# A change to a kernel

A Trainium2 kernel in raw Bass. Each change is traced through the code before it is run; then its result is given, and at the end why.

## The inputs

From the reference program:

~~~python
D_MODEL = 1024
BATCH = 1
SEQ = 256
DEPTH = 2
GRID_W = 64
CTX_LEN = 256
EPS = 1e-6
ROPE_BASE = 10000.0
ATTN_BLOCK = 128
A_HEADS = 4
A_DK = 128
A_DV = 128
A_WIDTH = A_HEADS * A_DK
HGRN_CHUNK = 16
B_HEADS = 4
B_HALF = 64
B_DV = 2 * B_HALF
B_WIDTH = B_HEADS * B_DV
EVEN_IN = 5 * A_WIDTH + 3 * B_WIDTH
C_HEADS = 16
C_KV_HEADS = 4
C_HEAD_DIM = 64
C_WINDOW = 128
ODD_IN = (C_HEADS + 2 * C_KV_HEADS) * C_HEAD_DIM
N_EXPERTS = 16
N_GROUPS = 4
EXPERTS_PER_GROUP = N_EXPERTS // N_GROUPS
TOP_K = 2
D_EXPERT = 1024
MOE_BLOCK = 128
N_EVEN = (DEPTH + 1) // 2
N_ODD = DEPTH // 2
F32 = jnp.float32
DEPTH_2 = 1
F_GROUP_W = 128
F_WIDTH = D_MODEL // 2
F_GROUPS = F_WIDTH // F_GROUP_W
D_INNER = (3 * D_MODEL) // 2
SSD_HEAD_DIM = 64
SSD_HEADS = D_INNER // SSD_HEAD_DIM
SSD_GROUPS = 4
D_STATE = 128
CONV_W = 3
CHUNK = 128
CONV_CH = D_INNER + 2 * SSD_GROUPS * D_STATE
N_BRANCH = 2
P_IN = F_WIDTH + D_INNER + CONV_CH + 2 * SSD_HEADS + N_BRANCH * D_MODEL
EC_FACTOR = 2
def setup_inputs(seed=0):
    out = dict(first_inputs(seed))
    for name, value in second_inputs(seed + 1).items():
        if name != "x":
            out[name + "_2"] = value
    return out
def setup_inputs(seed=0):
    import zlib
    import numpy as np
    out = dict(_drawn_inputs(seed))
    spreads = {}
    factors = {'hgrn_lb_logits': 3.872,
     'hgrn_onorm_g': 3.215,
     'swa_sink': 8.0,
     'norm_ffn_post_2': 4.029,
     'd_skip_2': 2.953}
    for name, (base, spread) in spreads.items():
        noise = np.random.default_rng([zlib.crc32(name.encode()), seed]).standard_normal(out[name].shape)
        drawn = base * np.exp(spread * noise) if base else spread * noise
        out[name] = __import__('jax').numpy.asarray(drawn.astype(out[name].dtype))
    for name, factor in factors.items():
        out[name] = (out[name] * factor).astype(out[name].dtype)
    return out
~~~

## The kernel

This version passes the check below. Parts that the changes do not touch are left out, as marked.

~~~python
import math
import numpy as np
import concourse.bass as bass
from concourse import mybir
P = 128
D = 1024
NS = 5
SLOT = 8 * 512
F32 = mybir.dt.float32
U32 = mybir.dt.uint32
I32 = mybir.dt.int32
F32R = mybir.dt.float32r
# ... lines 13 to 17 left out
XROWS = 23 * P
C_ID, C_LE, C_LT, C_GE, C_COS, C_SIN, C_ROT, C_NF, C_NB = 0, 128, 256, 384, 512, 768, 1024, 1152, 1280
C_IOTA, C_ONE, C_EX, C_GW, C_REP, C_SUM = 1408, 1440, 1441, 1457, 1461, 1473
C_KEEP = 1489
# ... lines 22 to 76 left out
        self.sem, self.base, self.step = sem, base, step
    def __call__(self, n):
        return self.sem, self.base + self.step * (n + 1)
class Signals:
    def __init__(self, nc):
        self.nc, self.idle, self.made = nc, {}, 0
    def new(self, name, by, step=1):
        idle = self.idle.setdefault(by, [])
        if idle:
            sem, base = idle.pop(0)
        else:
            self.made += 1
            sem, base = self.nc.alloc_semaphore(f"{name}_{self.made}"), 0
        sig = Sig(sem, base, step)
        sig.by = by
        return sig
    def retire(self, total, *sigs):
        for s in sigs:
            self.idle[s.by].append((s.sem, s.base + s.step * total))
class Steps:
    def __init__(self, eng, sem):
        self.eng, self.sem, self.n = eng, sem, 0
    def add(self, ins):
        ins.then_inc(self.sem, 1)
        self.n += 1
    @property
    def now(self):
        return self.sem, self.n
    def settle(self, ins):
        self.add(ins)
        self.eng.wait_ge(self.sem, self.n)
class Pieces:
    def __init__(self):
        self.rows, self.at = [], {}
        self.slot, self.use, self.prev, self.order, self.count = [], [], [], [], {"pe": 0, "dve": 0}
    def add(self, key, src, by, k=8, width=512):
        self.at[key] = len(self.rows)
# ... lines 114 to 135 left out
def program(nc, I, out):
    pe, dve, act, pool, sp = nc.tensor, nc.vector, nc.scalar, nc.gpsimd, nc.sync
    S = Signals(nc)
    vs = Steps(dve, nc.alloc_semaphore("vector_step"))
    gs = Steps(pool, nc.alloc_semaphore("gpsimd_step"))
    met = {e: Steps(e, nc.alloc_semaphore(f"{n}_met")) for e, n in ((pe, "tensor"), (dve, "vector"), (act, "scalar"))}
    def meet(eng):
        mine = met[eng]
        mine.add(eng.drain())
        for e, s in met.items():
            if e is not eng:
                eng.wait_ge(s.sem, mine.n)
# ... lines 148 to 152 left out
    def tile(name, words, at, dt=F32, parts=P):
        placed[0] += 1
        return nc.alloc_sbuf_tensor_at(f"{name}_{placed[0]}", [parts, words], dt, offset=low + 4 * at)[:, :]
    top = [0]
# ... lines 157 to 160 left out
    ring_t = fixed("ring", NS * SLOT)
    X0 = top[0]
    X = fixed("X", 4 * D).rearrange("p (c d) -> p c d", c=4)
    MOD = fixed("MOD", D, parts=12)
    KC = fixed("KC", C_KEEP + 7)[:, 0:C_KEEP]
    ones = fixed("ones", P)
    CT = fixed("CT", 32)
    CP0 = top[0]
# ... lines 169 to 174 stand in the diff
    A0 = top[0]
    ROOM = 22360
    ident = KC[:, C_ID:C_ID + P]
    PS = nc.alloc_psum_tensor("PS", [P, 4096], F32)[:, :]
    def bank(i, n=1):
        return PS[:, i * 512:(i + n) * 512]
    def room(name, words, at, dt=F32, parts=P):
        assert at + words <= ROOM, (name, at + words)
        return tile(name, words, A0 + at, dt, parts)
    def chunked(a, c):
        return a.rearrange("p (c n) -> p c n", c=c)
# ... lines 186 to 189 left out
    def ready_table(func):
        n = readied[0]
        readied[0] += 1
        act.activation(column(1856 + n, 1), ones[:, 0:1], func)
    XP = nc.dram_tensor("XP", [XROWS, D], F32).ap()
    YP = nc.dram_tensor("YP", [XROWS, D], F32).ap()
    M0 = nc.dram_tensor("M0", [12, D], F32).ap()
    M1 = nc.dram_tensor("M1", [12, D], F32).ap()
    M2 = nc.dram_tensor("M2", [12, D], F32).ap()
    HD = nc.dram_tensor("HD", [P, 8 * 512], F32).ap()
    def mm(o, l, r, start, stop, **kw):
        return pe.matmul(o, l, r, start=start, stop=stop, **kw)
    W = Pieces()
# ... lines 203 to 205 left out
    moe = {"g": I["moe_w_gate"], "u": I["moe_w_up"], "d": I["moe_w_down"]}
# ... lines 207 to 210 left out
    PAIRS = (("g", 0), ("g", 1), ("u", 0), ("u", 1), ("d", 0), ("d", 1))
# ... lines 212 to 239 left out
    end1 = len(W.rows)
# ... lines 241 to 261 left out
                for h in range(2):
                    for e in (e0, e0 + 1):
                        W.add((2, e, m, h), cols(last_experts[m][0, e], 0, k0=512 * h, k=4, width=D), "pe", k=4, width=D)
    end2 = len(W.rows)
# ... lines 266 to 271 stand in the diff
    cut_high = S.new("cut_high", "act")
    cut_low = S.new("cut_low", "dve")
    unit_done = S.new("unit_done", "pe")
    wide_slots = {}
    def piece(key):
        n = W.at[key]
        s, (_, _, k, width) = W.slot[n], W.rows[n]
        a = ring_t[:, s * SLOT:(s + 1) * SLOT] if s < NS else wide_slots[s]
        return chunked(a[:, 0:k * width], k), n
# ... lines 281 to 285 left out
    def landed(n):
        return landed_sems[W.slot[n]], 16 * (W.use[n] + 1)
    def consumed(n):
        return used(W.order[n])
# ... lines 290 to 307 left out
    def sync_pieces(start, end):
        for n in range(start, end):
            src, by, k, width = W.rows[n]
            before = W.prev[n]
            if before is not None and W.rows[before][1] == "pe":
                sp.wait_ge(*consumed(before))
            elif before is not None:
                sp.wait_ge(*cut_low(last_unit[before]))
            dst, _ = piece(next_key[n])
            sp.dma_start(dst, src).then_inc(landed(n)[0], 16)
    next_key = {n: key for key, n in W.at.items()}
    class Cut:
# ... lines 320 to 323 left out
        def weights(self, i):
            if self.source:
                return self.source(i)
            return piece_unit(*units[self.first + i])
        def through(self, i):
            return self.done(self.first + i)
        def scalar(self, i):
            if i >= self.n:
                return
            w, there = self.weights(i)
            act.wait_ge(*there)
            if i >= len(self.bufs):
                act.wait_ge(*self.done(self.first + i - len(self.bufs)))
            act.copy(self.bufs[i % len(self.bufs)][0], w).then_inc(self.high.sem, 1)
        def vector(self, i):
            if i >= self.n:
                return
            w, _ = self.weights(i)
            high, low = self.bufs[i % len(self.bufs)]
            dve.wait_ge(*self.high(self.first + i))
            dve.tensor_tensor(low, w, high.bitcast(F32), ALU.subtract).then_inc(self.low.sem, 1)
        def tensor_T(self, i, outs, parts, q):
# ... lines 346 to 355 left out
            last.then_inc(self.done.sem, 1)
# ... lines 357 to 376 left out
    def two(a):
        return a.rearrange("p (c t) -> p c t", c=2)
    def of_chunk(parts, c):
        return tuple((lambda k, a=a: a[:, k, c * P:(c + 1) * P]) for a in parts)
    def normed(chunks, shift, scale, U, HT, rs, squares, there=(), mod_there=()):
# ... lines 382 to 475 left out
    def small(n):
        small_top[0] += n
        return column(small_top[0] - n, n)
    def to_row(src):
        return src.rearrange("(a b) -> a b", a=1)
    def to_all(src, n):
        return to_row(src).to_broadcast([P, n])
# ... lines 483 to 485 left out
    MODS = []
# ... lines 487 to 501 left out
    mod_out = S.new("mod_out", "act_q", 16)
# ... lines 503 to 507 left out
    def mod_gpsimd(u):
        _, _, bias, gains, _, _, h = MODS[u]
        _, GB, br = mod_tiles(u)
        sl = slice(512 * h, 512 * h + 512)
# ... lines 512 to 519 left out
        for row, g in gains:
            for r in range(2):
                pool.dma_start(GB[row + r:row + r + 1, :], to_row(g)[:, sl]).then_inc(loaded.sem, 16)
    def mod_tensor(u):
        tag, half, _, _, _, js, h = MODS[u]
        sums, _, br = mod_tiles(u)
# ... lines 526 to 547 left out
    def mod_vector(u):
        tag, _, _, _, dst, js, h = MODS[u]
        sums, GB, _ = mod_tiles(u)
        for _ in js:
# ... lines 552 to 559 left out
    def mod_scalar(u):
        _, _, _, _, dst, js, h = MODS[u]
        _, GB, _ = mod_tiles(u)
        for _ in js:
# ... lines 564 to 568 left out
        for _ in g:
# ... lines 570 to 622 left out
    H = chunked(room("H", 4 * D, 0), 4)
# ... lines 624 to 662 left out
        sl = slice(2 * q, 2 * q + 2)
        act.copy(HP[0][:, sl, :], HT[:, sl, :]).then_inc(part_high.sem, 1)
    def part_vector(HT, HP, q):
        sl = slice(2 * q, 2 * q + 2)
# ... lines 667 to 768 left out
    for eng in (pe, act, dve):
# ... lines 770 to 796 left out
        e2, _, ee, kk, qq, _, _, _ = hgrn_tiles[d]
# ... lines 798 to 801 left out
        _, lt, _, _, _, A_, tA, Sf = hgrn_tiles[d]
# ... lines 803 to 827 left out
        for step, c in enumerate(chunk_order(d)):
# ... lines 829 to 858 left out
                    ins.then_inc(R["weighed"].sem, 1)
# ... lines 860 to 891 left out
        _, lt, _, _, _, A_, tA, Sf = hgrn_tiles[d]
# ... lines 893 to 906 left out
        for step, c in enumerate(chunk_order(d)):
# ... lines 908 to 942 left out
        _, lt, _, _, _, A_, tA, Sf = hgrn_tiles[d]
# ... lines 944 to 951 left out
        for step, c in enumerate(chunk_order(d)):
# ... lines 953 to 1006 left out
    def mods(one, us, at=None):
# ... lines 1008 to 1026 left out
    in_turns(hgrn_tensor(0), hgrn_tensor(1), mods(mod_tensor, range(2, 6), at=BESIDE_LEVELS))
    in_turns(hgrn_vector(0), hgrn_vector(1), mods(mod_vector, range(2, 6), at=BESIDE_LEVELS))
    in_turns(hgrn_scalar(0), hgrn_scalar(1), mods(mod_scalar, range(2, 6), at=BESIDE_LEVELS))
    for eng in (pe, act, dve):
# ... lines 1031 to 1080 left out
    for eng in (pe, act, dve):
# ... lines 1082 to 1100 left out
    NZ = XROWS // P
# ... lines 1102 to 1172 left out
        sl = slice(2 * q, 2 * q + 2)
# ... lines 1174 to 1200 left out
    for eng in (pe, act, dve):
# ... lines 1202 to 1326 left out
    for eng in (pe, act, dve):
# ... lines 1328 to 1336 left out
    gate_spread, gate_taken = S.new("gate_spread", "pe"), S.new("gate_taken", "dve")
    added, gained = S.new("added", "dve"), S.new("gained", "dve")
    x_squared = S.new("x_squared", "act")
    cutW = Cut(wo_units, 8, cut_bufs)
    def wo_tensor():
# ... lines 1342 to 1347 left out
        for r in range(2):
# ... lines 1349 to 1352 left out
            last.then_inc(gate_spread.sem, 1)
        for h in range(2):
            if h:
                pe.wait_ge(*gate_taken(1))
            for q in range(4):
                cutW.tensor(4 * h + q, [bank(4 * h + c) for c in allc], [of_chunk(YP_, c) for c in allc], q, q == 0, q == 3)
    def wo_scalar():
        for t in range(8):
            c, j = t // 2, 4 * (t % 2)
            act.wait_ge(*y_turned(t))
            act.copy(YP_[0][:, j:j + 4, c * P:(c + 1) * P], chunked(bank(t), 4)).then_inc(y_high.sem, 1)
        for i in range(8):
            cutW.scalar(i)
        for c in allc:
            act.wait_ge(*gained(4 + c))
            if c:
                act.wait_ge(*x_squared(c - 1))
            act.activation(SQ, X[:, c, :], ACT.Square, accum_out=XS[:, c:c + 1]).then_inc(x_squared.sem, 1)
    def wo_vector():
        for t in range(8):
# ... lines 1373 to 1375 left out
            dve.tensor_tensor(YP_[1][:, j:j + 4, sl], chunked(bank(t), 4), YP_[0][:, j:j + 4, sl].bitcast(F32),
                              ALU.subtract).then_inc(y_low.sem, 1)
        cutW.vector(0)
        cutW.vector(1)
        for r in range(2):
            dve.wait_ge(*gate_spread(r))
            dve.tensor_copy(gate_rows[r], bank(4 + 2 * r, 2)).then_inc(gate_taken.sem, 1)
        for h in range(2):
# ... lines 1384 to 1387 left out
            dve.wait_ge(*gate_taken(1))
            dve.wait_ge(*x_back(1))
            for c in allc:
                k = 4 * h + c
                if k > 1:
                    dve.wait_ge(*gained(k - 2))
                dve.tensor_tensor(branch[c % 2], bank(k), gate_rows[c // 2][:, sl], ALU.mult).then_inc(added.sem, 1)
                dve.wait_ge(*added(k))
                dve.tensor_tensor(X[:, c, sl], X[:, c, sl], branch[c % 2], ALU.add).then_inc(gained.sem, 1)
# ... lines 1397 to 1399 left out
    for eng in (pe, act, dve):
# ... lines 1401 to 1406 left out
    NOVER = 7
    def routed(layer, chunks, BL, zeroed, resume):
        wide = BL == P
        nch = len(chunks)
        N, Gn = 16 * nch, 4 * nch
        start = met[pe].n
        H = chunked(room("H", nch * D, 0), nch)
        HT = chunked(room("HT", nch * D, nch * D), 8)
        small_top[0] = 0
        rb, rw = small(16), small(256)
        rw3 = chunked(rw, 8)
        parts = room("logit_parts", nch * P, 2 * nch * D)
        v3 = lambda a: a.rearrange("p (c e) -> p c e", e=16)
        g4 = lambda a: a.rearrange("p (g e) -> p g e", e=4)
        c4 = lambda a: a.rearrange("p (c g) -> p c g", g=4)
        aff, sel, o1, o2, t1, t2, pos, blk, tt = (small(N) for _ in range(9))
        M = small(N + 16)
# ... lines 1424 to 1429 stand in the diff
        chance, row_turned, row_made = S.new("chances", "act"), S.new("row_turned", "pe"), S.new("row_made", "act")
        chosen, placed_ = S.new("chosen", "dve"), S.new("placed", "dve")
        sent = S.new("sent", "pool_q", 16)
        norm = normed(chunks, 6, 8, H, HT, XS, None)
        def route_gpsimd():
            after_meeting(pool, start)
            pool.memset(rw, 0.0).then_inc(rw_set.sem, 1)
            pool.wait_ge(*rw_set(0))
            pool.dma_start(rw3[:, :, 0:16], I["router_w"].rearrange("(c p) e -> p c e", p=P)).then_inc(rw_in.sem, 16)
# ... lines 1439 to 1448 stand in the diff
                        out=XP[:, :], out_offset=bass.IndirectOffsetOnAxis(ap=DST[:, k * nch + i:k * nch + i + 1], axis=0),
# ... lines 1450 to 1455 stand in the diff
            for k in range(8):
                q = k % 4
                last = mm(bank(0)[32 * q:32 * q + 32, 0:nch * P], rw3[:, k, :], HT[:, k, 0:nch * P], k < 4, k > 3, skip_group_check=True)
            last.then_inc(parts_made.sem, 1)
            for t in range(2 * nch):
                c, g = divmod(t, 2)
                if t == nch // 2:
                    route_sums()
                if t > 5:
                    pe.wait_ge(*row_made(t - 6))
# ... lines 1466 to 1471 stand in the diff
            for j in range(1, nch + 1):
                last = mm(b[:, 16 * j:N + 16], ones, M[:, 0:N + 16 - 16 * j], False, j == nch)
            last.then_inc(counted.sem, 1)
        def route_sums():
# ... lines 1476 to 1479 left out
        def route_scalar():
            def rows(ts):
                for t in ts:
                    c, g = divmod(t, 2)
                    act.wait_ge(*row_turned(t))
                    act.copy(H[:, c, 512 * g:512 * g + 512], bank(2 + t % 6)).then_inc(row_made.sem, 1)
            ready_table(ACT.Sigmoid)
            act.wait_ge(*logits(0))
            act.activation(aff, bank(1)[:, 0:N], ACT.Sigmoid).then_inc(chance.sem, 1)
            rows(range(2 * nch))
        def first_of_max(dst, val, weights, view, k):
# ... lines 1491 to 1494 left out
            vs.settle(dve.tensor_tensor(view(dst), view(dst), red.unsqueeze(2).to_broadcast([P, nch, k]), ALU.is_equal))
        def route_vector():
            for s in norm.ready:
                dve.wait_ge(*s)
            dve.wait_ge(*parts_made(0))
# ... lines 1500 to 1505 stand in the diff
            s4 = g4(sel)
            h2, l2 = hi.rearrange("p (g e) -> p g e", e=2), lo.rearrange("p (g e) -> p g e", e=2)
            vs.settle(dve.tensor_tensor(h2, s4[:, :, 0:2], s4[:, :, 2:4], ALU.max))
# ... lines 1509 to 1514 left out
            first_of_max(gt, gs_, KC[:, C_GW:C_GW + 4], c4, 4)
            vs.settle(dve.tensor_scalar(gt, gt, 1.0, 2 * BIG, ALU.subtract, ALU.mult))
            vs.settle(dve.tensor_tensor(g4(t1), g4(sel), gt.unsqueeze(2).to_broadcast([P, Gn, 4]), ALU.add))
            first_of_max(o1, t1, ew, v3, 16)
# ... lines 1519 to 1524 stand in the diff
            vs.settle(dve.tensor_tensor(den, wk[0], wk[1], ALU.add))
            vs.settle(dve.reciprocal(den, den))
            for k in range(2):
# ... lines 1528 to 1534 stand in the diff
            vs.settle(dve.tensor_tensor_scan(inc, ones[:, 0:16], exc, 0.0, ALU.mult, ALU.add))
            vs.settle(dve.tensor_tensor(exc, inc, exc, ALU.subtract))
            vs.settle(dve.tensor_scalar(blk, pos, float(BL), None, ALU.is_ge))
            for q in (2.0 * BL, 3.0 * BL):
                vs.settle(dve.scalar_tensor_tensor(out=blk, in0=pos, scalar=q, in1=blk, op0=ALU.is_ge, op1=ALU.add))
# ... lines 1540 to 1547 left out
            for k, o in enumerate((o1, o2)):
                vs.settle(dve.tensor_tensor(t2, o, t1, ALU.mult))
                vs.settle(dve.tensor_reduce(rowf[:, k * nch:(k + 1) * nch], v3(t2), AX.X, ALU.add))
            dve.tensor_copy(DST[:, 0:2 * nch], rowf).then_inc(placed_.sem, 1)
            for j in range(NOVER):
                vs.settle(dve.tensor_scalar(t2[:, 0:16], inc, float(j), None, ALU.is_le))
# ... lines 1554 to 1560 stand in the diff
        norm.vector()
        route_tensor()
        route_scalar()
# ... lines 1564 to 1570 stand in the diff
        by8 = lambda a: chunked(a, 8)
        if wide:
            xeT = [[by8(room("xeT", 1024, 2048 * i + 1024 * j, F32R)) for j in range(2)] for i in range(2)]
            hidT = [by8(room("hidT", 1024, 4096 + 1024 * j, F32R)) for j in range(2)]
            bufs = [[room("cut", 1024, 6144 + 2048 * i + 1024 * j, F32R) for j in range(2)] for i in range(4)]
            xe = [room("xe", D, 14336 + D * i) for i in range(2)]
            hid = [room("hid", D, 16384 + D * i) for i in range(2)]
            yo = [room("yo", D, 18432 + D * i) for i in range(2)]
        else:
            xeT = [by8(room("xeT", 512, 512 * i)) for i in range(2)]
            hidT = [by8(room("hidT", 512, 1024 + 512 * i)) for i in range(2)]
            xe = [room("xe", D, 2048 + D * i) for i in range(2)]
            hid = [room("hid", 512, 4096 + 512 * i) for i in range(2)]
            yo = [room("yo", 512, 5120), tile("yo", 512, CP0)]
        order = (("g", 0), ("g", 1), ("u", 0), ("u", 1), ("d", 0), ("d", 1))
        class Blocks:
# ... lines 1587 to 1608 left out
            def __getitem__(self, at):
                m, mt, h = at
# ... lines 1611 to 1616 left out
            def unit(self, i):
                m, j = divmod(i, 24)
                w, there, _ = self[m, "gud"[j // 8], j // 4 % 2]
# ... lines 1620 to 1636 left out
        def wide_turn_scalar(B, t, dst, j):
            act.wait_ge(*B.turned(t))
            act.copy(dst[0][:, j:j + 4, :], chunked(bank(6 + t % 2), 4)).then_inc(B.high.sem, 1)
        def wide_turn_vector(B, t, dst, j):
            dve.wait_ge(*B.high(t))
            dve.tensor_tensor(dst[1][:, j:j + 4, :], chunked(bank(6 + t % 2), 4), dst[0][:, j:j + 4, :].bitcast(F32),
                              ALU.subtract).then_inc(B.low.sem, 1)
# ... lines 1644 to 1653 left out
        def wide_hid_tensor(B, m):
            for h in range(2):
                pe.wait_ge(*B.hidden(2 * m + h))
# ... lines 1657 to 1663 left out
        def wide_product(B, m, mt, ks=range(8)):
# ... lines 1665 to 1672 left out
        def wide_cuts_scalar(B, m, mt, ks=range(8), end=24 * 16):
# ... lines 1674 to 1676 left out
        def wide_cuts_vector(B, m, mt, ks=range(8), end=24 * 16):
# ... lines 1678 to 1800 left out
        def narrow_pair(B, m, mt, T, b):
            for part in range(2):
                w, there, _ = B[m, mt, part]
# ... lines 1804 to 1889 left out
        for eng in (pe, act, dve):
            meet(eng)
        for eng in (pool, sp):
            after_meeting(eng, met[pe].n)
        many = nc.values_load(OE[0:1, 8:9], min_val=0, max_val=NOVER)
# ... lines 1895 to 1941 left out
        for eng in (pe, act, dve):
# ... lines 1943 to 1953 left out
        fg = room("final_g", D, 8192)
        groups = sorted({c // 2 for c in chunks})
        row_in = [S.new(f"row_in_{i}", "pool_q", 16) for i in range(nch)]
        mod_in2 = S.new("mod_next", "pool_q", 16)
        fg_in = S.new("final_in", "pool_q", 16) if layer else None
        gate_spread, scaled = S.new("gate_spread", "pe"), S.new("scaled", "act")
        gained, x_squared = S.new("gained", "dve"), S.new("x_squared", "act")
# ... lines 1961 to 1969 left out
                pool.dma_start(fg, to_all(I["final_norm_g"], D)).then_inc(fg_in.sem, 16)
# ... lines 1971 to 2003 left out
        for eng in (pe, act, dve):
# ... lines 2005 to 2009 left out
    mod_there, _, _ = routed(0, allc, P, xp_zero(2 * NZ - 17), (end0, moe1 + NS))
    HT = chunked(room("HT", 8 * 512, 0), 8)
    H = chunked(room("H", 4 * D, 4096), 4)
# ... lines 2013 to 2102 left out
    for eng in (pe, act, dve):
# ... lines 2104 to 2210 left out
    for eng in (pe, act, dve):
# ... lines 2212 to 2220 left out
    gate_spread, gate_taken = S.new("gate_spread", "pe"), S.new("gate_taken", "dve")
    projected, added, gained = S.new("projected", "pe"), S.new("added", "dve"), S.new("gained", "dve")
    x_squared = S.new("x_squared", "act")
# ... lines 2224 to 2258 left out
    for eng in (pe, act, dve):
# ... lines 2260 to 2279 left out
    mod_there, fg_there, fg = routed(1, xc, 64, None, (end1, moe2))
# ... lines 2281 to 2306 left out
    H = chunked(room("H", 4 * D, 4096), 4)
# ... lines 2308 to 2403 left out
        def silu(i):
            ch = chunk_at(i)
            T = 512 if ch < 16 else 256
            act.wait_ge(*conv_done(i))
            act.activation(conv_dst(ch)[:, 0:T], cv[ch % 4][:, 0:T], ACT.Silu).then_inc(conv_silu.sem, 1)
# ... lines 2409 to 2486 left out
    for eng in (pe, act, dve):
# ... lines 2488 to 2499 left out
    STATES = (("to", 0, 2, True), ("to", 1, 3, True), ("to", 0, 3, False), ("to", 1, 2, False), ("from", 0, 0, True),
              ("from", 1, 1, True), ("to", 0, 0, False), ("to", 1, 1, False), ("from", 0, 1, False), ("from", 1, 0, False))
    weighted, op_made, op_taken = S.new("weighted", "dve"), S.new("op_made", "pe"), S.new("op_taken", "dve")
# ... lines 2503 to 2524 left out
        for k, (_, d, c, _) in enumerate(STATES[0:2]):
# ... lines 2526 to 2537 left out
        def weigh(n):
            _, d, c, _ = STATES[into[n]]
            if n > 1:
                dve.wait_ge(*op_made(into[n - 2]))
            dve.tensor_tensor(heads(XWs[n % 2]), heads(XH[:, c, :]),
                              WS[:, c * 48 + d * 24:c * 48 + d * 24 + 24].unsqueeze(2).to_broadcast([P, 24, 64]),
                              ALU.mult).then_inc(weighted.sem, 1)
# ... lines 2545 to 2575 left out
    for eng in (pe, act, dve):
# ... lines 2577 to 2586 left out
    weighed, y_made, y_added = S.new("weighed", "dve"), S.new("y_made", "pe"), S.new("y_added", "dve")
# ... lines 2588 to 2628 left out
        def weigh(u):
            v = 12 * c + u
            dd, ww = decay[v % 3], WW[v % 3]
            dve.wait_ge(*decay_exped(v))
            if v > 2:
                dve.wait_ge(*y_made(v - 3))
            both = dd.rearrange("p (h d t) -> p h d t", h=2, d=2)
            vs.settle(dve.tensor_tensor(two(ww), both[:, :, 0, :], both[:, :, 1, :], ALU.add))
            dve.tensor_tensor(two(ww), two(ww), CB[:, u // 3 * P:(u // 3 + 1) * P].unsqueeze(1).to_broadcast([P, 2, P]),
                              ALU.mult).then_inc(weighed.sem, 1)
# ... lines 2639 to 2662 left out
    for eng in (pe, act, dve):
# ... lines 2664 to 2697 left out
    m_turned, gate_spread = S.new("m_turned", "pe"), S.new("gate_spread", "pe")
# ... lines 2699 to 2701 left out
    gained, x_squared = S.new("gained", "dve"), S.new("x_squared", "act")
# ... lines 2703 to 2981 left out
    for eng in (pe, act, dve):
# ... lines 2983 to 2989 left out
    rs, rw = small(8), small(256)
# ... lines 2991 to 2995 left out
    H, HT2 = chunked(room("H", 2 * D, 13312), 2), chunked(X[:, 2:4, :].rearrange("p c d -> p (c d)"), 8)
# ... lines 2997 to 3002 left out
    hid = [X[:, 2 + i, :] for i in range(2)]
    hidT = [chunked(room("hidT", D, 13312 + D * i), 8) for i in range(2)]
# ... lines 3005 to 3007 left out
    row_turned, row_made, row_low = S.new("row_turned", "pe"), S.new("row_made", "act"), S.new("row_low", "dve")
    logits, af_turned, pz_turned, xe_made, sw_turned = (S.new(n, "pe") for n in (
        "logits", "affinity_turned", "places_turned", "xe_made", "sw_turned"))
    shifted, af_made, placed_, picked, sw_made = (S.new(n, "dve") for n in (
        "shifted", "affinities", "places", "picked", "sw_made"))
# ... lines 3013 to 3142 left out
    for eng in (pe, act, dve):
# ... lines 3144 to 3149 left out
    silu_, hidden, h_turned, h_taken = S.new("silu", "act"), S.new("hidden", "dve"), S.new("h_turned", "pe"), S.new("h_taken", "dve")
    ye_taken, summed = S.new("ye_taken", "act"), S.new("tokens_summed", "pe")
    gate_spread, gate_taken = S.new("gate_spread", "pe"), S.new("gate_taken", "dve")
# ... lines 3153 to 3261 left out
~~~

## The check

Each version is built for the chip and then run in the instruction-level simulator with its race detector on. The run must end, and the outputs must be finite and agree with the reference within bounds. A version can fail by a data race, a semaphore race, a deadlock, NaN or inf, wrong values, a read of memory that it has not written, or a refusal by the build. The simulator fills memory that was never written with NaN and refuses most reads of bytes that still belong to an earlier tile.

## Change 1, to the kernel above

~~~diff
--- before.py
+++ after.py
@@ -169,6 +169,7 @@
     CP = fixed("CP", 672).rearrange("p (a c n) -> p a c n", a=2, c=8)
     SM = fixed("SM", 2304)
     XS = fixed("XS", 4, room=8)
+    SQ0 = top[0]
     SQ = fixed("SQ", D, mybir.dt.bfloat16, room=D // 2)
     DST = fixed("DST", 8, U32)
     OE = fixed("OE", 16, I32, parts=1)
@@ -266,6 +267,8 @@
     W.place(range(NS), 0, end0)
     W.place(range(NS), end0, end1, extra=(5, 6, 7, 10), first=moe1 + NS)
     W.place(range(3), end1, moe2)
+    for n in range(end1, end1 + 3):
+        W.prev[n] = max(i for i in range(end1) if W.slot[i] == W.slot[n])
     W.place((), moe2, end2, extra=(3, 4, 8, 11, 9), once=(9,), first=moe2 + 3, going=moe2 - 3)
     landed_sems = [nc.alloc_semaphore(f"piece_landed_{n}") for n in range(12)]
     used = S.new("piece_used", "pe")
@@ -1424,6 +1427,16 @@
         hi, lo, mid, gs_, gt = small(2 * Gn), small(2 * Gn), small(Gn), small(Gn), small(Gn)
         red, den, wk, rowf = small(nch), small(nch), [small(nch), small(nch)], small(2 * nch)
         cnt, inc, exc, ew, oe = (small(16) for _ in range(5))
+        oe_made = S.new("oe_made", "dve")
+        if not wide:
+            mod_in2 = S.new("mod_next", "pool_q", 16)
+            reach, share, firsts = small(N), small(N), small(64)
+            picks = [small(2 * 64) for _ in range(2)]
+            shares_T = [small(2 * P) for _ in range(2)]
+            weighted = rw
+            gate_twice = tile("gate_twice", 512, SQ0)
+            picked, bank_read, gate_taken = (S.new(n, "dve") for n in ("picked", "bank_read", "gate_taken"))
+            gate_spread = S.new("gate_spread", "pe")
         rb_in, rw_in = S.new("router_b_in", "pool_q", 16), S.new("router_w_in", "pool_q", 16)
         rw_set, parts_made, parts_kept = S.new("router_w_set", "pool"), S.new("logit_parts", "pe"), S.new("logit_parts_kept", "dve")
         logits, counted = S.new("logits", "pe"), S.new("counted", "pe")
@@ -1439,10 +1452,14 @@
             pool.dma_start(rb, to_all(I["router_b"], 16)).then_inc(rb_in.sem, 16)
             if layer:
                 second_inputs_gpsimd()
+            if not wide:
+                pool.wait_ge(*mod_out(5))
+                pool.wait_ge(*gate_spread(0))
+                pool.dma_start(MOD, M2).then_inc(mod_in2.sem, 16)
+                return
             pool.wait_ge(*placed_(0))
             pool.wait_ge(*row_made(2 * nch - 1))
-            if zeroed:
-                pool.wait_ge(*zeroed)
+            pool.wait_ge(*zeroed)
             for i, c in enumerate(chunks):
                 for k in range(2):
                     pool.indirect_dma_start(
@@ -1450,6 +1467,11 @@
                         in_=H[:, c, :], in_offset=None).then_inc(sent.sem, 16)
             pool.wait_ge(*sent(2 * nch - 1))
         def route_tensor():
+            if not wide:
+                for h in range(2):
+                    last = mm(bank(6)[64 * h:64 * h + 64, :], ident[0:12, 10:11].to_broadcast([12, 64]),
+                              MOD[:, h * 512:h * 512 + 512], True, True)
+                last.then_inc(gate_spread.sem, 1)
             pe.wait_ge(*rw_in(0))
             for s in norm.ready:
                 pe.wait_ge(*s)
@@ -1466,6 +1488,9 @@
                 for j in range(4):
                     last = pe.transpose(bank(2 + t % 6)[:, j * P:(j + 1) * P], HT[:, 4 * g + j, c * P:(c + 1) * P], ident)
                 last.then_inc(row_turned.sem, 1)
+            if not wide:
+                mm(bank(1)[:, 256:320], ones, KC[:, C_LE:C_LE + 64], True, True)
+                pe.wait_ge(*row_made(2 * nch - 1))
             pe.wait_ge(*chosen(0))
             b = bank(1)[:, 128:128 + N + 16]
             mm(b, KC[:, C_LT:C_LT + P], M, True, False)
@@ -1500,6 +1525,9 @@
             dve.tensor_copy(parts, bank(0)[:, 0:nch * P]).then_inc(parts_kept.sem, 1)
             dve.memset(M[:, N:N + 16], 0.0)
             vs.settle(dve.tensor_scalar(ew, KC[:, C_EX:C_EX + 16], -1.0, 16.0, ALU.mult, ALU.add))
+            if not wide:
+                dve.wait_ge(*gate_spread(0))
+                dve.tensor_copy(gate_twice, bank(6)).then_inc(gate_taken.sem, 1)
             dve.wait_ge(*chance(0))
             dve.wait_ge(*rb_in(0))
             vs.settle(dve.tensor_tensor(v3(sel), v3(aff), rb.unsqueeze(1).to_broadcast([P, nch, 16]), ALU.add))
@@ -1519,6 +1547,12 @@
             vs.settle(dve.scalar_tensor_tensor(out=t1, in0=o1, scalar=-4 * BIG, in1=t1, op0=ALU.mult, op1=ALU.add))
             first_of_max(o2, t1, ew, v3, 16)
             dve.tensor_tensor(M[:, 0:N], o1, o2, ALU.add).then_inc(chosen.sem, 1)
+            if not wide:
+                dve.wait_ge(*counted(0))
+                vs.settle(dve.scalar_tensor_tensor(out=reach, in0=bank(1)[:, 128:128 + N], scalar=1.0, in1=M[:, 0:N],
+                                                   op0=ALU.add, op1=ALU.mult))
+                pick(0, bank(1)[:, 256:320])
+                dve.tensor_copy(firsts, bank(1)[:, 256:320])
             for k, o in enumerate((o1, o2)):
                 vs.settle(dve.tensor_tensor(t2, o, aff, ALU.mult))
                 vs.settle(dve.tensor_reduce(wk[k], v3(t2), AX.X, ALU.add))
@@ -1528,7 +1562,13 @@
                 vs.settle(dve.tensor_tensor(wk[k], wk[k], den, ALU.mult))
             dve.wait_ge(*counted(0))
             vs.settle(dve.tensor_copy(pos, bank(1)[:, 128:128 + N]))
-            vs.settle(dve.tensor_copy(cnt, bank(1)[:, 128 + N:144 + N]))
+            if not wide:
+                dve.tensor_copy(cnt, bank(1)[:, 128 + N:144 + N]).then_inc(bank_read.sem, 1)
+                dve.wait_ge(*bank_read(0))
+                vs.settle(dve.tensor_tensor(share, M[:, 0:N], aff, ALU.mult))
+                vs.settle(dve.tensor_tensor(v3(share), v3(share), den.unsqueeze(2).to_broadcast([P, nch, 16]), ALU.mult))
+            else:
+                vs.settle(dve.tensor_copy(cnt, bank(1)[:, 128 + N:144 + N]))
             vs.settle(dve.tensor_scalar(exc, cnt, float(BL), None, ALU.is_gt))
             for q in (2.0 * BL, 3.0 * BL):
                 vs.settle(dve.scalar_tensor_tensor(out=exc, in0=cnt, scalar=q, in1=exc, op0=ALU.is_gt, op1=ALU.add))
@@ -1554,7 +1594,275 @@
                 vs.settle(dve.tensor_reduce(oe[:, j:j + 1], t2[:, 0:16], AX.X, ALU.add))
             vs.settle(dve.tensor_scalar(oe[:, 0:NOVER], oe[:, 0:NOVER], 15.0, None, ALU.min))
             dve.tensor_copy(OE[0:1, 0:NOVER], oe[0:1, 0:NOVER])
-            dve.tensor_copy(OE[0:1, 8:9], inc[0:1, 15:16])
+            dve.tensor_copy(OE[0:1, 8:9], inc[0:1, 15:16]).then_inc(oe_made.sem, 1)
+        def pick(m, places):
+            dve.tensor_tensor(two(picks[m % 2]), places.unsqueeze(1).to_broadcast([P, 2, 64]),
+                              v3(reach)[:, :, m:m + 1].to_broadcast([P, 2, 64]), ALU.is_equal).then_inc(picked.sem, 1)
+        def near_experts():
+            by8 = lambda a: chunked(a, 8)
+            xeT = [by8(room("xeT", 512, 2048 + 512 * i)) for i in range(2)]
+            hid = [room("hid", 512, 3072 + 512 * i) for i in range(2)]
+            hidT = [by8(room("hidT", 512, 4096 + 512 * i)) for i in range(2)]
+            yo = [room("yo", 512, 5120), tile("yo", 512, CP0)]
+            x_turned, x_taken = S.new("x_turned", "pe"), S.new("x_taken", "act")
+            silu, hidden = S.new("silu", "act"), S.new("hidden", "dve")
+            h_turned, h_taken = S.new("h_turned", "pe"), S.new("h_taken", "dve")
+            weighed, share_turned, share_taken = S.new("weighed", "dve"), S.new("share_turned", "pe"), S.new("share_taken", "act")
+            y, summed = S.new("y", "dve"), S.new("summed", "pe")
+            gained, x_squared = S.new("gained", "dve"), S.new("x_squared", "act")
+            fg_in = S.new("final_in", "pool_q", 16)
+            fg = room("final_g", D, 8192)
+            def weights(m, mt, h):
+                w, n = piece((1, m, mt, h))
+                return w, landed(n), consumed(n)
+            def pick_tensor(m):
+                pe.wait_ge(*picked(m))
+                if m:
+                    pe.wait_ge(*silu(m - 1))
+                for k in range(8):
+                    for c in range(2):
+                        last = mm(bank(0)[:, 64 * k:64 * k + 64], H[:, c, k * P:(k + 1) * P],
+                                  picks[m % 2][:, 64 * c:64 * c + 64], c == 0, c == 1)
+                last.then_inc(x_turned.sem, 1)
+            def product(m, mt, T, b):
+                for part in range(2):
+                    w, there, _ = weights(m, mt, part)
+                    pe.wait_ge(*there)
+                    for k in range(4):
+                        c = 4 * part + k
+                        for h in range(2):
+                            last = mm(b[64 * h:64 * h + 64, :], T[:, c, :], w[:, k, 512 * h:512 * h + 512], c == 0, c == 7)
+                    last.then_inc(used.sem, 1)
+            def sum_tensor(m):
+                i = m % 2
+                pe.wait_ge(*y(m))
+                pe.wait_ge(*share_taken(m))
+                for c in range(2):
+                    for h in range(2):
+                        sl = slice(64 * h, 64 * h + 64)
+                        last = mm(bank(4 + 2 * c + h), shares_T[i][sl, c * P:(c + 1) * P], yo[i][sl, :], m == 0, m == 15)
+                last.then_inc(summed.sem, 1)
+            def near_tensor(m):
+                i = m % 2
+                pe.wait_ge(*x_taken(m))
+                product(m, "g", xeT[i], bank(0))
+                if m:
+                    sum_tensor(m - 1)
+                else:
+                    pe.wait_ge(*bank_read(0))
+                product(m, "u", xeT[i], bank(1))
+                if m < 15:
+                    pick_tensor(m + 1)
+                pe.wait_ge(*hidden(m))
+                if m:
+                    pe.wait_ge(*h_taken(m - 1))
+                for j in range(4):
+                    last = pe.transpose(bank(3)[:, j * P:(j + 1) * P], hid[i][:, j * P:(j + 1) * P], ident)
+                last.then_inc(h_turned.sem, 1)
+                pe.wait_ge(*weighed(m))
+                for c in range(2):
+                    last = pe.transpose(bank(1)[:, c * P:(c + 1) * P], weighted[:, c * P:(c + 1) * P], ident)
+                last.then_inc(share_turned.sem, 1)
+                pe.wait_ge(*h_taken(m))
+                if m:
+                    pe.wait_ge(*y(m - 1))
+                product(m, "d", hidT[i], bank(2))
+            def take_scalar(m):
+                act.wait_ge(*x_turned(m))
+                act.copy(xeT[m % 2], chunked(bank(0), 8)).then_inc(x_taken.sem, 1)
+            def near_scalar(m):
+                i = m % 2
+                act.wait_ge(*weights(m, "g", 1)[2])
+                act.activation(hid[i], bank(0), ACT.Silu).then_inc(silu.sem, 1)
+                if m < 15:
+                    take_scalar(m + 1)
+                act.wait_ge(*share_turned(m))
+                act.copy(shares_T[i], bank(1)[:, 0:2 * P]).then_inc(share_taken.sem, 1)
+            def weigh(m):
+                if m:
+                    dve.wait_ge(*share_turned(m - 1))
+                dve.wait_ge(*picked(m))
+                for c in range(2):
+                    last = dve.tensor_scalar(two(weighted[:, c * P:(c + 1) * P]),
+                                             picks[m % 2][:, 64 * c:64 * c + 64].unsqueeze(1).to_broadcast([P, 2, 64]),
+                                             share[:, 16 * c + m:16 * c + m + 1], None, ALU.mult)
+                last.then_inc(weighed.sem, 1)
+            def near_vector(m):
+                i = m % 2
+                if m < 15:
+                    if m:
+                        dve.wait_ge(*x_turned(m - 1))
+                    pick(m + 1, firsts)
+                weigh(m)
+                dve.wait_ge(*weights(m, "u", 1)[2])
+                dve.wait_ge(*silu(m))
+                dve.tensor_tensor(hid[i], hid[i], bank(1), ALU.mult).then_inc(hidden.sem, 1)
+                dve.wait_ge(*h_turned(m))
+                dve.tensor_copy(hidT[i].rearrange("p (h j) t -> p j h t", h=2),
+                                bank(3).rearrange("p (j h t) -> p j h t", j=4, h=2)).then_inc(h_taken.sem, 1)
+                dve.wait_ge(*weights(m, "d", 1)[2])
+                dve.wait_ge(*gate_taken(0))
+                dve.tensor_tensor(yo[i], bank(2), gate_twice, ALU.mult).then_inc(y.sem, 1)
+            dve.wait_ge(*bank_read(0))
+            pick_tensor(0)
+            take_scalar(0)
+            for m in range(8):
+                near_tensor(m)
+                near_scalar(m)
+                near_vector(m)
+            for eng in (pe, act, dve, pool, sp):
+                eng.wait_ge(*oe_made(0))
+            many = nc.values_load(OE[0:1, 8:9], min_val=0, max_val=NOVER)
+            for m in range(8, 16):
+                near_tensor(m)
+                near_scalar(m)
+                near_vector(m)
+            sum_tensor(15)
+            late = lambda name, by, step=1: S.new("late_" + name, "late_" + by, step)
+            late_xe = [room("xe", D, 10240 + D * i) for i in range(2)]
+            late_rows = [room("row", D, 12288 + D * i) for i in range(4)]
+            late_sent, late_xe_in = late("sent", "pool_q", 16), [late(f"xe_in_{i}", "sp_q", 16) for i in range(2)]
+            late_in = [late(f"piece_in_{i}", "sp_q", 16) for i in range(NS)]
+            late_used, late_x_turned, late_h_turned = late("piece_used", "pe"), late("x_turned", "pe"), late("h_turned", "pe")
+            late_x_taken, late_silu = late("x_taken", "act"), late("silu", "act")
+            late_hidden, late_h_taken, late_y = late("hidden", "dve"), late("h_taken", "dve"), late("y", "dve")
+            late_stored = [late(f"stored_{i}", "act_q", 16) for i in range(2)]
+            late_done, late_back, late_found = late("done", "act"), late("rows_back", "pool_q", 16), late("found", "dve")
+            ls = Steps(dve, nc.alloc_semaphore("late_step"))
+            def late_piece(m, mt, h):
+                k = PAIRS.index((mt, h))
+                w = chunked(ring_t[:, k % NS * SLOT:(k % NS + 1) * SLOT], 4)
+                return w, late_in[k % NS](m if k % NS else 2 * m + k // NS), late_used(6 * m + k)
+            def late_product(m, mt, T, b):
+                for part in range(2):
+                    w, there, _ = late_piece(m, mt, part)
+                    pe.wait_ge(*there)
+                    for k in range(4):
+                        c = 4 * part + k
+                        for h in range(2):
+                            last = mm(b[64 * h:64 * h + 64, :], T[:, c, :], w[:, k, 512 * h:512 * h + 512], c == 0, c == 7)
+                    last.then_inc(late_used.sem, 1)
+            def late_gpsimd():
+                pool.wait_ge(*placed_(0))
+                pool.wait_ge(*row_made(2 * nch - 1))
+                for i, c in enumerate(chunks):
+                    for k in range(2):
+                        pool.indirect_dma_start(
+                            out=XP[:, :], out_offset=bass.IndirectOffsetOnAxis(ap=DST[:, k * nch + i:k * nch + i + 1], axis=0),
+                            in_=H[:, c, :], in_offset=None).then_inc(late_sent.sem, 16)
+            def late_sync(m):
+                expert = nc.sync.value_load(OE[0:1, m:m + 1], min_val=0, max_val=15)
+                if m == 0:
+                    sp.wait_ge(*late_sent(2 * nch - 1))
+                    sp.wait_ge(*consumed(end1 - 1))
+                if m > 1:
+                    sp.wait_ge(*late_x_turned(m - 2))
+                sp.dma_start(late_xe[m % 2][0:BL, :], XP[(m + 16) * BL:(m + 17) * BL, :]).then_inc(late_xe_in[m % 2].sem, 16)
+                for k, (mt, h) in enumerate(PAIRS):
+                    if k >= NS:
+                        sp.wait_ge(*late_used(6 * m + k - NS))
+                    elif m:
+                        sp.wait_ge(*late_used(6 * m - 6 + (k if k else NS)))
+                    v = moe[mt][layer].rearrange("e (c p) n -> p e c n", p=P)
+                    sp.dma_start(ring_t[:, k % NS * SLOT:(k % NS + 1) * SLOT].rearrange("p (e c n) -> p e c n", e=1, c=4),
+                                 v[:, bass.ds(expert, 1), 4 * h:4 * h + 4, :]).then_inc(late_in[k % NS].sem, 16)
+            def late_tensor(m):
+                i = m % 2
+                pe.wait_ge(*late_xe_in[i](m // 2))
+                for j in range(8):
+                    last = pe.transpose(bank(3)[:, j * 64:(j + 1) * 64], late_xe[i][0:64, j * P:(j + 1) * P], ident[0:64, 0:64])
+                last.then_inc(late_x_turned.sem, 1)
+                pe.wait_ge(*late_x_taken(m))
+                late_product(m, "g", xeT[i], bank(0))
+                late_product(m, "u", xeT[i], bank(1))
+                pe.wait_ge(*late_hidden(m))
+                for j in range(4):
+                    last = pe.transpose(bank(3)[:, j * P:(j + 1) * P], hid[i][:, j * P:(j + 1) * P], ident)
+                last.then_inc(late_h_turned.sem, 1)
+                pe.wait_ge(*late_h_taken(m))
+                if m:
+                    pe.wait_ge(*late_y(m - 1))
+                late_product(m, "d", hidT[i], bank(2))
+            def late_scalar(m):
+                i = m % 2
+                act.wait_ge(*late_x_turned(m))
+                act.copy(xeT[i], chunked(bank(3), 8)).then_inc(late_x_taken.sem, 1)
+                act.wait_ge(*late_piece(m, "g", 1)[2])
+                act.activation(hid[i], bank(0), ACT.Silu).then_inc(late_silu.sem, 1)
+                act.wait_ge(*late_y(m))
+                for h in range(2):
+                    act.dma_start(YP[(m + 16) * 64:(m + 17) * 64, 512 * h:512 * h + 512],
+                                  yo[i][64 * h:64 * h + 64, :]).then_inc(late_stored[i].sem, 16)
+                act.wait_ge(*late_stored[i](2 * (m // 2) + 1))
+            def late_vector(m):
+                i = m % 2
+                dve.wait_ge(*late_piece(m, "u", 1)[2])
+                dve.wait_ge(*late_silu(m))
+                dve.tensor_tensor(hid[i], hid[i], bank(1), ALU.mult).then_inc(late_hidden.sem, 1)
+                dve.wait_ge(*late_h_turned(m))
+                dve.tensor_copy(hidT[i].rearrange("p (h j) t -> p j h t", h=2),
+                                bank(3).rearrange("p (j h t) -> p j h t", j=4, h=2)).then_inc(late_h_taken.sem, 1)
+                dve.wait_ge(*late_piece(m, "d", 1)[2])
+                if m > 1:
+                    dve.wait_ge(*late_stored[i](2 * (m // 2) - 1))
+                dve.tensor_tensor(yo[i], bank(2), gate_twice, ALU.mult).then_inc(late_y.sem, 1)
+            def late_block(m):
+                late_sync(m)
+                late_tensor(m)
+                late_scalar(m)
+                late_vector(m)
+                if m + 1 < NOVER:
+                    with nc.If(many > m + 1):
+                        late_block(m + 1)
+                    with nc.Else():
+                        pass
+                sp.wait_ge(*late_used(6 * m + 5))
+            def late_sums():
+                act.drain().then_inc(late_done.sem, 1)
+                there, at = t1[:, 0:2 * nch], t1[:, 2 * nch:4 * nch]
+                ls.settle(dve.tensor_scalar(there, rowf, 16.0 * BL, None, ALU.is_ge))
+                ls.settle(dve.tensor_scalar(at, rowf, 16.0 * BL, None, ALU.subtract))
+                ls.settle(dve.tensor_tensor(at, at, there, ALU.mult))
+                ls.settle(dve.tensor_scalar(at, at, 16.0 * BL, None, ALU.add))
+                dve.wait_ge(*late_sent(2 * nch - 1))
+                dve.tensor_copy(DST[:, 0:2 * nch], at).then_inc(late_found.sem, 1)
+                for k in range(2):
+                    ls.settle(dve.tensor_tensor(wk[k], wk[k], there[:, k * nch:(k + 1) * nch], ALU.mult))
+                pool.wait_ge(*late_done(0))
+                pool.wait_ge(*late_found(0))
+                for n in range(2 * nch):
+                    pool.indirect_dma_start(
+                        out=late_rows[n], out_offset=None, in_=YP[:, :],
+                        in_offset=bass.IndirectOffsetOnAxis(ap=DST[:, n:n + 1], axis=0)).then_inc(late_back.sem, 16)
+                dve.wait_ge(*late_back(2 * nch - 1))
+                for i, c in enumerate(chunks):
+                    for k in range(2):
+                        ls.settle(dve.scalar_tensor_tensor(out=X[:, c, :], in0=late_rows[k * nch + i], scalar=wk[k][:, i:i + 1],
+                                                           in1=X[:, c, :], op0=ALU.mult, op1=ALU.add))
+            with nc.If(many > 0):
+                late_gpsimd()
+                late_block(0)
+                late_sums()
+            with nc.Else():
+                pass
+            pool.wait_ge(*consumed(end1 - 1))
+            pool.dma_start(fg, to_all(I["final_norm_g"], D)).then_inc(fg_in.sem, 16)
+            dve.wait_ge(*summed(15))
+            for c in chunks:
+                dve.tensor_tensor(X[:, c, :], X[:, c, :], bank(4 + 2 * c, 2), ALU.add).then_inc(gained.sem, 1)
+            ready_table(ACT.Sqrt)
+            for i, c in enumerate(chunks):
+                act.wait_ge(*gained(i))
+                if i:
+                    act.wait_ge(*x_squared(i - 1))
+                act.activation(SQ, X[:, c, :], ACT.Square, accum_out=XS[:, c:c + 1]).then_inc(x_squared.sem, 1)
+            sync_pieces(*resume)
+            for eng in (pe, act, dve):
+                meet(eng)
+            S.retire(16, picked, x_turned, x_taken, silu, hidden, h_turned, h_taken, weighed, share_turned, share_taken, y, summed)
+            S.retire(1, bank_read, oe_made, gate_spread, gate_taken, mod_in2, fg_in)
+            S.retire(nch, gained, x_squared)
+            return mod_in2(0), fg_in(0), fg
         route_gpsimd()
         norm.tensor()
         norm.scalar()
@@ -1564,7 +1872,10 @@
         route_vector()
         S.retire(1, rb_in, rw_in, rw_set, parts_made, parts_kept, logits, counted, chance, chosen, placed_)
         S.retire(2 * nch, row_turned, row_made)
+        if not wide:
+            return near_experts()
         S.retire(2 * nch, sent)
+        S.retire(1, oe_made)
         for eng in (pe, act, dve):
             eng.wait_ge(*sent(2 * nch - 1))
             meet(eng)
~~~

### Trace

1. The diff, hunk by hunk.
- `SQ0` records the offset of `SQ` (512 words).
- `W.prev[n]` for pieces `end1..end1+2` becomes the last earlier piece in the same ring slot.
- New `oe_made`; when not wide: `mod_in2`, `picked`, `bank_read`, `gate_taken`, `gate_spread`, small columns `reach`, `share`, `firsts`, `picks`, `shares_T`, `weighted = rw`, `gate_twice` over `SQ0`.
- `route_gpsimd`, not wide: loads `M2` into `MOD` and returns; the scatter to `XP` goes.
- `route_tensor`: gate matmuls into bank 6; a count row into `bank(1)[:, 256:320]`; a wait on `row_made`.
- `route_vector`: bank 6 to `gate_twice`; `reach`, `pick(0)`, `firsts`, `share`, `bank_read`; `oe_made`.
- `near_experts`: banks 0 to 3 for work, 4 to 7 for sums, an overflow path under `nc.If`, the tail and retires.
- `routed` returns `near_experts()` when not wide.

2. Shapes and space. The narrow call is `routed(1, xc, 64, ...)`; `two(picks)` and `range(2)` imply nch = 2, N = 32. The definition of `xc` is left out. Small columns before: 16 + 256 + 288 + 48 + 56 + 12 + 80 = 756. Added: 32 + 32 + 64 + 256 + 512 = 896, total 1652. That is below column 1856 used by `ready_table` and below 2304. In room, `H` is 0..2048, `HT` 2048..4096, `parts` 4096..4352, late rows end at 16384 of 22360. It fits.

3. Bank 6 in the routing. t runs 0..3, so row transposes use banks 2..5 and bank 6 stays with the gate. `gate_twice` aliases `SQ`; the last Square into `SQ` came before a meeting, and the next follows `gained`, after `summed(15)` and `y(15)`, the last read of `gate_twice`. The bank 6 read ends at `gate_taken(0)`, which precedes `y(0)`, which `sum_tensor(0)` waits on. `MOD` is overwritten only after `gate_spread(0)`. Whether the PE's `MOD` read is ordered with its load at the head of `route_tensor`, and whether `norm` reads `MOD` late, lies in lines left out.

4. Bank 1 in the routing. The new start matmul at 256:320 precedes the `b` group, so it clears no live bits. Does it meet the Sigmoid read of `bank(1)[:, 0:N]`? The added line is `mm(bank(1)[:, 256:320], ...)` and `pe.wait_ge(*row_made(2 * nch - 1))` comes after it, not before. `route_sums()` runs at t == 1 and signals `logits`; ScalarE then does `act.wait_ge(*logits(0))` and reads bank 1. PE goes on with t = 1, 2, 3, whose `row_made` wait needs t > 5 and never fires. The printed head of that loop is partly cut (lines 1466 on are in the diff and show only the transposes). So PE reaches the new matmul with no wait on `chance(0)`. The Trainium skill, PSUM — Partial Sum Buffer, states that a PE write and a ScalarE read in one bank and quadrant collide even at disjoint columns. Both cover all 128 partitions. The Sigmoid read and this write have no ordering edge in the printed lines. `route_sums` itself is left out, but it can only precede `logits`, so it cannot wait on `chance`. This is a PSUM bank conflict in bank 1. The `b` matmul is safe by contrast: `chosen(0)` follows `chance(0)`.

5. VectorE reads after `counted(0)`. `reach` is settled, then `pick(0, ...)` reads one PSUM input and one SBUF input, legal. `firsts` is copied without an increment; later settles on `vs` follow it before `pick(1)`. All bank 1 reads end at `bank_read`, which PE waits on before `product(0, "u")`. ScalarE's Sigmoid is long done. Closed by `pe.wait_ge(*bank_read(0))`.

6. `pick_tensor(0)` and aliases. `H` rows are ordered by `row_made(3)`. Bank 0 was read into `parts` before `picked(0)`. `xeT` and `hid` overlay `HT`; `take_scalar(0)` follows `x_turned(0)`, whose matmuls complete after the transposes reading `HT`. `hidT[0]` overlays `parts`, written after `h_turned(0)`, later than `route_sums`. Each column group of 64 in bank 0 runs c = 0 then c = 1 adjacent, so a later start clears bits only of finished groups. Sound.

7. Steady loop, m = 0, 1, 15. Bank 0: g(m) after `x_taken(m)`; `pick_tensor(m+1)` after `silu(m)`. Bank 1: u(1) needs the reads of `hidden(0)` and `share_taken(0)`; PE waited on both, the latter in `sum_tensor(0)`. The share transpose follows `hidden(m)`. Bank 3 waits `h_taken(m-1)`; bank 2 waits `y(m-1)`. `weighted` waits `share_turned(m-1)`; at m = 0 it overwrites `rw`, read by router matmuls completed before `counted`. `picks[(m+1)%2]` waits `x_turned(m-1)`, and `weigh(m-1)` completed through `share_turned`: at m = 1, `weigh(0)` signals `weighed(0)`, PE transposes, and VectorE waited `h_turned(0)` only, which precedes `weighed(0)` on PE; but `consumed(0,"d",1)` follows it and VectorE waited for that. Closed. `yo[i]` at m = 2: `sum_tensor(0)` ran in `near_tensor(1)`, before d(2). `shares_T[0]` at m = 2 likewise follows `share_turned(2)`. `hid[i]` rewritten by Silu at m+2 after g(m+2), after its transposes. No cycle: `picked(m+1)` is issued at the top of `near_vector(m)`.

8. `sum_tensor`. Row tiles h = 0 and h = 1 go to banks 4 + 2c + h, different banks, which satisfies the rule on row tiles. Banks 4 and 5 were read by ScalarE before `row_made(3)`. Accumulation starts at m == 0, one group per bank. The tail reads `bank(4 + 2 * c, 2)`, correct if `xc` is 0, 1.

9. Semaphores. `placed_` and `row_made` are retired before `near_experts` runs. The idle list for "dve" hands out first-in entries, so `hidden`, `h_taken`, `weighed`, `y`, `gained` may reuse `placed_`'s semaphore; `late_gpsimd` then waits on a value already passed, which holds since all engines waited `oe_made(0)`. Whether the detector counts such a stale wait as a race depends on the idle queue, which cannot be formed; it arises only when `many > 0`. With 512 choices over 16 experts the mean is 32 against 64 slots.

10. Overflow path, briefly. `late_x` transposes into bank 3 at m = 0 follow `h_taken(15)`; `XP` rows up to 23 × 64 fit. Unwritten `XP` rows are read with `zeroed` None, but layer 0 zeroed `XP`. The late `yo` write follows `sum_tensor(15)` through `late_used`.

11. Weighing. The build limits hold as far as printed. The first fault met is step 4: the count matmul writes bank 1 while the Sigmoid may read bank 1, with the closing wait placed one line too late. It is unordered on every schedule, though the bytes are disjoint, so it rests on bank-level detection. The stale-wait question of step 9 ranks below. The forecast is a data race as a PSUM bank conflict.

Verdict before the run: it fails with a data race (chance of passing: 35 in 100).

### Result

The version failed with a data race.

~~~text
PsumBankConflict: PSUM bank conflict (core 0): Activation READ(PS) and the earlier PE WRITE(PS) both use PSUM bank 1, partitions 0-31, and nothing orders them: the earlier instruction is PE instruction #5576 and engine Activation is only synchronized with PE instructions through #5563.
Prior Instruction I-15703 :  PE Matmult out=[dt.float32@PS_set+768:[[4096, 128], [1, 64]]] in=[dt.float32@KC_4_52_set+128:[[1496, 128], [1, 64]], dt.float32@ones_5_53_set:[[128, 128], [1, 128]]] start_tensor_calc=True stop_tensor_calc=True tile_size=(128, 128) tile_position=(0, 0) 
Current Instruction I-15711 : ACT Activation wait:S[t_made_1_56]>=9 out=[dt.float32@SM_8_56_set+272:[[2304, 128], [1, 32]]] in=[dt.float32@PS_set+512:[[4096, 128], [1, 32]], 0, 1, 0] func=ActivationFunctionType.Sigmoid  update:S[odd_made_22]++1
~~~

## Trying a fix

Step 4 found this fault: PE #5576, the `ones` by `C_LE` matmul at `PS_set+768`, meets the Sigmoid read at `PS_set+512` in bank 1, and ScalarE is synchronized with PE only through #5563. The write needs an edge from the read, which `chosen(0)` carries because VectorE waits for `chance(0)` before it.

~~~diff
--- before.py
+++ after.py
@@ -1490,7 +1490,8 @@
                 last.then_inc(row_turned.sem, 1)
             if not wide:
-                mm(bank(1)[:, 256:320], ones, KC[:, C_LE:C_LE + 64], True, True)
                 pe.wait_ge(*row_made(2 * nch - 1))
             pe.wait_ge(*chosen(0))
+            if not wide:
+                mm(bank(1)[:, 256:320], ones, KC[:, C_LE:C_LE + 64], True, True)
             b = bank(1)[:, 128:128 + N + 16]
             mm(b, KC[:, C_LT:C_LT + P], M, True, False)
~~~

The Sigmoid now precedes the count matmul through `chance(0)` and `chosen(0)`. The matmul still precedes `counted(0)`, so `pick(0)` and `firsts` read finished values, and the following start clears only bits, not data. No count or space changes, and no wait cycle appears. The remaining risk is a second fault hidden in the expert loop, the overflow path or left-out lines; steps 5 to 8 hold, so passing is likelier than not. Chance of passing: 77 in 100.

The patched version passed the check.

The run confirms that the bank 1 conflict is gone and that no second fault showed; the patched version was not run on a chip. The patch cures the fault and keeps the change whole. `chosen(0)` comes later than the needed `chance(0)`, so the count matmul gives up its overlap with the expert choice. A `pe.wait_ge(*chance(0))` ahead of it would also supply the edge. The claim that step 8 holds rests on `xc`, which is left out.

## Why change 1 failed

The rule comes from the Trainium skill, PSUM — Partial Sum Buffer: two engines in one bank and quadrant collide even at disjoint columns. If the two overlap on a chip, the same page gives a `PSUM_COLLISION` error and mostly wrong data for the reader; how often they overlap was not measured.

In the passing kernel TensorE's next write to the bank after the logits was the one into `b`, which stands behind `pe.wait_ge(*chosen(0))`.

The trace in hindsight. Step 4 decided it, with the right pair and bank. Its remark that the head of the loop is partly cut is false: the kernel listing prints it whole, so no wait is hidden there. Step 3 is false in calling `y(15)` the last read of `gate_twice`: when `many > 0`, `late_vector` reads it again, though `gained` still follows that read on VectorE. Neither slip touches the forecast.

The result settles step 11's doubt about disjoint bytes: the checker tracks banks. It also bears out N = 32, and so nch = 2, which step 2 inferred with `xc` left out. Step 3 left the `MOD` ordering to left-out lines, step 8 assumed `xc` is 0, 1, and step 10 said that layer 0 zeroed `XP`, which the printed lines show only by the name `xp_zero`. The patched version keeps those lines. Step 9 is wrong that the stale wait's safety depends on the idle queue: increments that a wait did not count are safe when they are ordered after those it counted, and the new signals on a reused semaphore come from the same engine, after the increments of `placed_` and `row_made`. Whether the `many > 0` path executed is not shown.

To carry over. When a change adds a matmul into spare columns of a PSUM bank, check that a wait placed before it orders it with every pending ScalarE or VectorE access to that bank and quadrant, since disjoint columns do not protect it. Otherwise give it a bank that is idle at that point.
